# Two-layer hybrid token-mixing trunk with grouped top-two expert routing

A Trainium2 kernel in raw Bass, and a series of changes to it. Each change is traced through the code, then its result is given.

Each of the `DEPTH` layers projects the normalised input through the first six of eight weight pieces held in two alternating buffers, mixes tokens by spatial gating, attention and retention, projects the result through the last two, and then routes every token to two of sixteen experts. Expert work is cut into items of one expert pair with 64 slots per expert; the vector engine counts them and stores the layer's range in `items`, which SP, the PE, the scalar engine and the vector engine itself load into registers after `items_ready`. SP streams weights, PE runs matmuls and transposes into eight PSUM banks, and the scalar and vector engines evacuate and transform them. Semaphores order everything: `Signal.at(i, k)` turns a turn number and a count within it into the value to wait for. Turn numbers such as `g + l` and `prev + l` continue across layers, so each engine's loop bounds must agree.

## The inputs

The reference program's inputs, by name, type and shape:

~~~text
x: float32 [1, 256, 1024]
norm1: float32 [2, 1024]
w_in: float32 [2, 1024, 3072]
a_ln_g: float32 [2, 256]
a_ln_b: float32 [2, 256]
a_ws: float32 [2, 4, 128, 128]
a_bs: float32 [2, 4, 128]
ret_gn: float32 [2, 256]
w_out: float32 [2, 1024, 1024]
norm2: float32 [2, 1024]
router_g: float32 [2, 1024, 4]
router_gb: float32 [2, 4]
router_e: float32 [2, 1024, 16]
router_eb: float32 [2, 16]
w_gate: float32 [2, 16, 1024, 512]
w_up: float32 [2, 16, 1024, 512]
w_down: float32 [2, 16, 512, 1024]
final_norm: float32 [1024]
~~~

## The kernel

This version passes the check below. Parts that the changes do not touch are left out, as marked.

~~~python
import numpy as np
import concourse.bass as bass
from concourse import mybir
from contextlib import ExitStack
F32 = mybir.dt.float32
F32R = mybir.dt.float32r
I32 = mybir.dt.int32
ALU = mybir.AluOpType
ACT = mybir.ActivationFunctionType
AX = mybir.AxisListType
P = 128
D = 1024
SEQ = 256
DEPTH = 2
T = SEQ // P
DC = D // P
HD = 64
COLS = 512
HID = D // 2
HC = HID // P
A_W, B_W, C_W = D // 4, D // 2, D // 4
GROUPS, PER_GROUP = 4, 4
EXPERTS = GROUPS * PER_GROUP
PAIRS = EXPERTS // 2
SLOTS = P // 2
ROUTE = GROUPS + EXPERTS
EPS = 1e-6
NEG = -1e30
ROOT_MAGIC = float(0x5f3759df)
CONST_PARTS = [("ident", P), ("ones", P), ("logc", 3 * P), ("decay", 4 * 2 * P), ("cos", SEQ), ("sin", SEQ), ("swap", P),
# ... lines 31 to 35 left out
CONST_COLS = _n
CONST_FIRST = 2 * P
def constant_table():
    c = np.zeros((P, CONST_COLS), np.float32)
    def put(name, v):
        a, b = CONST_AT[name]
        c[:, a:b] = v.reshape(P, b - a)
    i = np.arange(P)
    put("ident", np.eye(P))
    def logc(t, s):
        d = t[:, None] - s[None, :]
        n = ((d >= 0) & (d <= 128)) * 1.0 + ((d >= 0) & (d % 4 == 0)) + ((d >= 0) & (d % 16 == 0))
        return np.where(n > 0, np.log(np.maximum(n, 1)), NEG)
# ... lines 49 to 66 left out
    put("slot", np.tile(1 + np.arange(SLOTS), (P, 1)))
    put("prio", np.tile(EXPERTS - np.arange(EXPERTS), (P, 1)))
# ... lines 69 to 71 left out
    def __init__(self, sem, turn, start=0):
        self.sem, self.turn, self.start = sem, turn, start
    def at(self, i, k):
        return i * self.turn + (k + self.start)
def hybrid_trunk(nc, x_in, norm1, w_in, a_ln_g, a_ln_b, a_ws, a_bs, ret_gn, w_out, norm2, router_g, router_gb,
                 router_e, router_eb, w_gate, w_up, w_down, final_norm, table, out):
    ctx = ExitStack()
    with ctx:
        ctx.enter_context(nc.allow_non_contiguous_dma("small parameters"))
        def sb(name, shape, dt=F32):
            return ctx.enter_context(nc.sbuf_tensor(name, shape, dt))
        def signal(name, turn, start=0):
            return Signal(ctx.enter_context(nc.semaphore(name)), turn, start)
        def settle(eng):
            eng.sem_inc(settled.sem)
        def over(name, shape, offset):
            return nc.alloc_sbuf_tensor_at(name, shape, F32R, offset=offset)
# ... lines 89 to 107 left out
        def shared(cols):
            nonlocal at
            at += cols
            return gate_b[:, at - cols:at]
# ... lines 112 to 163 left out
        psum = ctx.enter_context(nc.psum_tensor("psum", [P, 8, 512], F32))
        def C(name):
            a, b = CONST_AT[name]
            return const[:, a:b]
# ... lines 168 to 210 left out
        VSTEPS, VITEM, GSTEPS = 107, 3, 4
# ... lines 212 to 220 left out
        BQ, BK, ZA, CQK, CVG, BV = range(6)
        PIECE_BANK = (0, 2, 0, 2, 0, 0)
        PIECE_AFTER = {ZA: BQ + 1, CQK: BK + 1, CVG: ZA + 1, BV: CVG + 1}
        PIECE_COL = {BQ: 2 * A_W, BK: 2 * A_W + B_W, CQK: 2 * A_W + 3 * B_W, ZA: 0, BV: 2 * A_W + 2 * B_W,
                     CVG: 2 * A_W + 3 * B_W + 2 * C_W}
        SPLIT = {ZA: 0, CVG: 1, BV: 2, 6: 3, 7: 4}
        HI_BUFFER = {ZA: 0, CVG: 0, BV: 1, 6: 0, 7: 1}
        HI_AFTER = {CVG: ZA + 1, BV: CQK + 1, 6: CVG + 1, 7: BV + 1}
        def part_of(k):
            t, b = k // 2, k % 2
            return slice(None), slice(4 * b, 4 * b + 4), slice(t * P, (t + 1) * P)
        block = ctx.enter_context(nc.Block())
        @block.sync
        def _(sp):
            sp.dma_start(x[:], x_in.rearrange("b (t p) d -> p (b t) d", p=P)).then_inc(x_loaded.sem, 16)
            sp.wait_ge(range_zeroed.sem, 1)
            with sp.Fori(0, DEPTH) as l:
                first = sp.value_load(items[0:1, 1:2], min_val=0, max_val=4 * PAIRS * DEPTH)
                def load_piece(j, src):
                    s = j % 2
                    if j < 2:
                        sp.wait_ge(downed.sem, downed.at(first, 0))
                    else:
                        sp.wait_ge(projected.sem, projected.at(l, j - 1))
                    settle(sp)
                    sp.dma_start(piece[s], src).then_inc(piece_loaded[s].sem, 16)
                def load_halves(dst, src, loaded, used, g, q, back=0, halves=(0, 1), experts=(0, 1)):
                    for b in halves:
# ... lines 249 to 273 left out
                for n in range(2):
# ... lines 275 to 277 left out
                    load_halves(gate_w[1], gate_d, gate_loaded[1], None, None, l * PAIRS + 1, experts=(1 - n,))
                sp.wait_ge(items_ready.sem, items_ready.at(l, 1))
                settle(sp)
                last = sp.value_load(items[0:1, 1:2], min_val=PAIRS, max_val=4 * PAIRS * DEPTH)
                def pair(g):
                    return sp.snap((g & (PAIRS - 1)) + l * PAIRS)
                def load_next(g, q, back=0):
                    load_halves(up_w, up_d, up_loaded, upped, g, q, back)
                    load_halves(down_w, down_d, down_loaded, downed, g, q, back)
                def load_gate(g, o, q, halves, back=0):
                    load_halves(gate_w[o], gate_d, gate_loaded[o], gated, g, q, back, halves)
# ... lines 289 to 308 left out
        def _(pool):
            def load_mix_params(l):
                row = lambda a: a[bass.ds(l, 1), :]
                pool.dma_start(gain1[:], norm1[bass.ds(l, 1)].rearrange("l (p c) -> (l p) c", c=DC)).then_inc(gain1_loaded.sem, 16)
                pool.dma_start(ws[:], a_ws[bass.ds(l, 1)].rearrange("l g t s -> (l t) g s")).then_inc(ws_loaded.sem, 16)
                for dst, src in [
                        (bs[:], a_bs[bass.ds(l, 1)].rearrange("l g t -> (l t) g")),
                        (ln_g[:], row(a_ln_g).to_broadcast([P, A_W])),
                        (ln_b[:], row(a_ln_b).to_broadcast([P, A_W])),
                        (gn_g[:], row(ret_gn).to_broadcast([P, C_W]))]:
                    pool.dma_start(dst, src).then_inc(mix_params_loaded.sem, 16)
            load_mix_params(0)
            with pool.Fori(0, DEPTH) as l:
                step = [0]
                def link(ins):
                    step[0] += 1
                    ins.then_inc(g_step.sem, 1)
                    pool.wait_ge(g_step.sem, g_step.at(l, step[0]))
# ... lines 327 to 371 left out
                assert step[0] == GSTEPS, ("GSTEPS", step[0])
            pool.wait_ge(summed.sem, DEPTH + 1)
            pool.wait_ge(mix_params_loaded.sem, 16 * 4 * (DEPTH + 1))
            pool.wait_ge(gain1_loaded.sem, 16 * (DEPTH + 1))
            pool.wait_ge(ws_loaded.sem, 16 * (DEPTH + 1))
            pool.dma_start(za.rearrange("p t n -> p (t n)"),
                           final_norm.rearrange("(a n) -> a n", a=1).to_broadcast([P, D])).then_inc(final_loaded.sem, 16)
        @block.scalar
        def _(act):
            act.dma_start(const[:, 0:CONST_FIRST], table[:, 0:CONST_FIRST]).then_inc(ident_loaded.sem, 16)
            def square(t, dst):
                act.activation(dst[:], x[:, t, :], ACT.Square, accum_out=sumsq[:, t:t + 1]).then_inc(squared.sem, 1)
# ... lines 384 to 387 left out
            with act.Fori(0, DEPTH) as l:
                def copy_turned(bank, count):
                    t, b = bank // 2, bank % 2
                    act.wait_ge(turned.sem, turned.at(l, count))
                    act.activation(hT[:, 4 * b:4 * b + 4, t * P:(t + 1) * P], psum[:, 4 + bank, :].rearrange("p (c t) -> p c t", c=4),
                                   ACT.Copy).then_inc(turn_copied_a.sem, 1)
                def split_hi(j):
                    act.wait_ge(piece_loaded[j % 2].sem, piece_loaded[j % 2].at(l, 16 * (j // 2 + 1)))
                    if j in HI_AFTER:
                        act.wait_ge(projected.sem, projected.at(l, HI_AFTER[j]))
                    for b in range(2):
                        act.activation(piece_hi[HI_BUFFER[j]][:, 4 * b:4 * b + 4, :], piece[j % 2][:, 4 * b:4 * b + 4, :],
                                       ACT.Copy).then_inc(piece_hi_ready.sem, 1)
                def copy_piece(j, dst):
                    act.wait_ge(projected.sem, projected.at(l, j + 1))
                    act.activation(dst, psum[:, PIECE_BANK[j], :], ACT.Copy).then_inc(proj_copied_a.sem, 1)
                def exps(k):
                    act.wait_ge(masked.sem, masked.at(l, k + 1))
                    for j in range(4):
                        act.activation(scores[:, j, 0:P], scores[:, j, 0:P], ACT.Exp, bias=nmax[:, k, j:j + 1],
                                       accum_out=denom[:, k, j:j + 1])
                        ins = act.activation(scores[:, j, P:3 * P], scores[:, j, P:3 * P], ACT.Exp,
                                             bias=nmax[:, k, 4 + j:5 + j], accum_out=denom[:, k, 4 + j:5 + j])
                    ins.then_inc(exped.sem, 1)
                def copy_probs(k):
                    act.wait_ge(probs_turned.sem, probs_turned.at(l, k + 1))
                    for b in (0, 2):
                        ins = act.activation(probsT[:, k, b].rearrange("p j t -> p (j t)"), psum[:, 4 + b, :], ACT.Copy)
                    ins.then_inc(probs_copied_a.sem, 1)
# ... lines 417 to 424 left out
                act.wait_ge(gelu_arg.sem, gelu_arg.at(l, 1))
                act.activation(work1[:], work0[:], ACT.Exp, scale=-2.0 * float(np.sqrt(2.0 / np.pi))).then_inc(gelu_exp.sem, 1)
                split_hi(CVG)
                copy_piece(CQK, qkc[:, 0:2, :].rearrange("p c t -> p (c t)"))
# ... lines 429 to 451 left out
                def copy_pick(n, o):
                    act.wait_ge(pick_turned.sem, pick_turned.at(n, 1))
                    act.activation(pickT[:, o].rearrange("p t n -> p (t n)"), psum[:, 6, 0:SEQ], ACT.Copy).then_inc(pickT_ready.sem, 1)
                act.wait_ge(items_ready.sem, items_ready.at(l, 1))
                settle(act)
                first = act.value_load(items[0:1, 0:1], min_val=0, max_val=4 * PAIRS * DEPTH)
                last = act.value_load(items[0:1, 1:2], min_val=PAIRS, max_val=4 * PAIRS * DEPTH)
                copy_pick(first + l, 0)
                def item(g, o):
                    act.wait_ge(gated.sem, gated.at(g, 2))
                    act.activation(sig, psum[:, 0, :], ACT.Exp, scale=-1.0).then_inc(gate_exp.sem, 1)
                    act.wait_ge(he_turned.sem, he_turned.at(g, 1))
                    act.activation(heT.rearrange("p c n -> p (c n)"), psum[:, 0, :], ACT.Copy).then_inc(heT_ready.sem, 1)
                    copy_pick(g + l + 1, 1 - o)
                    for n in range(2):
                        act.wait_ge(downed.sem, downed.at(g, n + 1))
                        act.activation(y[:, n * COLS:(n + 1) * COLS], psum[:, 2 + n, :], ACT.Copy).then_inc(y_ready.sem, 1)
                with act.Fori(first, last, 2) as g0:
                    for o in range(2):
                        item(act.snap(g0 + o), o)
                act.wait_ge(x_added.sem, x_added.at(last, -1))
                square(0, work0)
        @block.tensor
        def _(pe):
            for used in (gated, upped, downed):
                for _ in range(used.start):
                    pe.nop().then_inc(used.sem, 1)
            ident = C("ident")
            pe.wait_ge(ident_loaded.sem, 16)
            pe.wait_ge(x_loaded.sem, 16)
            pe.wait_ge(range_zeroed.sem, 1)
            with pe.Fori(0, DEPTH) as l:
                prev = pe.value_load(items[0:1, 1:2], min_val=0, max_val=4 * PAIRS * DEPTH)
                def turn(src, t):
                    for b in range(2):
                        for c in range(4 * b, 4 * b + 4):
                            ins = pe.transpose(psum[:, 4 + 2 * t + b, (c % 4) * P:(c % 4 + 1) * P], src[:, t, c::DC], ident)
                        ins.then_inc(turned.sem, 1)
                def keep_warm(n, bank):
                    for _ in range(n):
                        pe.matmul(psum[:, bank, :], ident, C("decay")[:, 0:COLS], start=True, stop=True)
                def piece_arrived(j):
                    pe.wait_ge(piece_loaded[j % 2].sem, piece_loaded[j % 2].at(l, 16 * (j // 2 + 1)))
                def three_products(j, o, t, wait=False):
                    w = piece_hi[HI_BUFFER[j]], piece_lo[j % 2]
                    parts = ((0, 0), (1, 0), (0, 1))
                    for c in range(DC):
                        if wait and c % 4 == 0:
                            if j == 6:
                                pe.wait_ge(piece6_split.sem, piece6_split.at(l, c // 4 + 1))
                            else:
                                pe.wait_ge(piece_split.sem, piece_split.at(l, 2 * min(SPLIT[j], 3) + c // 4 + 1))
                        for n, (a, b) in enumerate(parts):
                            ins = pe.matmul(o, hT_parts[a][:, c, t * P:(t + 1) * P], w[b][:, c, :], start=(c == 0 and n == 0),
                                            stop=(c == DC - 1 and n == len(parts) - 1))
                    return ins
                def project(j, between=None):
                    w, bank = piece[j % 2], PIECE_BANK[j]
                    piece_arrived(j)
                    if j in PIECE_AFTER:
                        pe.wait_ge(proj_copied_a.sem, proj_copied_a.at(l, PIECE_AFTER[j]))
                        pe.wait_ge(proj_copied_d.sem, proj_copied_d.at(l, PIECE_AFTER[j]))
                    if j in (BQ, BK, CQK):
                        for m in range(4):
                            o = psum[:, bank + m // 2, (m % 2) * SEQ:(m % 2 + 1) * SEQ]
                            for c in range(DC):
                                if j == BQ and m == 0:
                                    pe.wait_ge(turn_copied_d.sem, turn_copied_d.at(l, c + 1))
                                ins = pe.matmul(o, w[:, c, m * P:(m + 1) * P], hT[:, c, :], start=(c == 0), stop=(c == DC - 1))
                            if m == 3:
                                ins.then_inc(projected.sem, 1)
                    else:
                        pe.wait_ge(hT_split.sem, hT_split.at(l, 1))
                        for t in range(T):
                            if t == 1 and between is not None:
                                between()
                            ins = three_products(j, psum[:, bank + t, :], t, wait=(t == 0))
                        ins.then_inc(projected.sem, 1)
                def score(k):
# ... lines 531 to 536 left out
                    for j in range(4):
                        q, kk = qkb[rows, j, :], qkb[rows, 4 + j, :]
                        pe.matmul(psum[:, 4, j * P:(j + 1) * P], q[:, 0:P], kk[:, 0:P], start=True, stop=True)
                        ins = pe.matmul(psum[:, 5 + j // 2, (j % 2) * SEQ:(j % 2 + 1) * SEQ], q[:, P:SEQ], kk,
                                        start=True, stop=True)
                    ins.then_inc(scored.sem, 1)
                def turn_probs(k):
                    pe.wait_ge(exped.sem, exped.at(l, k + 1))
                    for b in range(3):
                        for j in range(4):
                            ins = pe.transpose(psum[:, 4 + b, j * P:(j + 1) * P], scores[:, j, b * P:(b + 1) * P], ident)
                    ins.then_inc(probs_turned.sem, 1)
                def attend(k, bank):
                    pe.wait_ge(probs_copied_a.sem, probs_copied_a.at(l, k + 1))
                    pe.wait_ge(probs_copied_d.sem, probs_copied_d.at(l, k + 1))
                    for j in range(4):
                        cols = slice((2 * j + k) * HD, (2 * j + k + 1) * HD)
                        pe.matmul(psum[:, bank, j * HD:(j + 1) * HD], probsT[:, k, 0, j], vb[:, 0, cols], start=True, stop=True)
                        o = psum[:, bank, (4 + j) * HD:(5 + j) * HD]
                        pe.matmul(o, probsT[:, k, 1, j], vb[:, 0, cols], start=True, stop=False)
                        ins = pe.matmul(o, probsT[:, k, 2, j], vb[:, 1, cols], start=False, stop=True)
                    ins.then_inc(attended.sem, 1)
                def retain():
                    pe.wait_ge(decayed.sem, decayed.at(l, 1))
                    for j in range(4):
                        v = slice(j * HD, (j + 1) * HD)
                        pe.matmul(psum[:, 2, j * HD:(j + 1) * HD], scores[:, j, 0:P], vgc[:, 0, v], start=True, stop=True)
                        o = psum[:, 2, (4 + j) * HD:(5 + j) * HD]
                        pe.matmul(o, scores[:, j, P:2 * P], vgc[:, 0, v], start=True, stop=False)
                        ins = pe.matmul(o, scores[:, j, 2 * P:3 * P], vgc[:, 1, v], start=False, stop=True)
                    ins.then_inc(retained.sem, 1)
                for t in range(T):
                    pe.wait_ge(x_added.sem, x_added.at(prev, t - 1))
                    turn(x, t)
                pe.wait_ge(spread_ready.sem, spread_ready.at(l, 1))
                pe.matmul(psum[:, 3, 0:SEQ], C("ones"), spread, start=True, stop=True).then_inc(rstd_spread.sem, 1)
                project(BQ)
                pe.wait_ge(const_loaded.sem, 16)
                pe.wait_ge(ws_loaded.sem, ws_loaded.at(l, 16))
                for g in range(4):
                    ins = pe.transpose(psum[:, 7, g * P:(g + 1) * P], ws[:, g, :], ident)
                ins.then_inc(ws_turned.sem, 1)
                project(BK)
                score(0)
                project(ZA)
                turn_probs(0)
                project(CQK)
                score(1)
                pe.wait_ge(proj_copied_a.sem, proj_copied_a.at(l, CQK + 1))
                pe.wait_ge(proj_copied_d.sem, proj_copied_d.at(l, CQK + 1))
                for n in range(2):
                    ins = pe.matmul(psum[:, 2 + n, :], C("swap"), qkc[:, 2 * n:2 * n + 2, :].rearrange("p c t -> p (c t)"),
                                    start=True, stop=True)
                ins.then_inc(swapped.sem, 1)
                project(CVG)
# ... lines 592 to 594 left out
                for c in range(2):
                    if c == 1:
                        pe.wait_ge(probs_copied_a.sem, probs_copied_a.at(l, 2))
                    for tile in range(2):
                        for j in range(2):
                            rows = slice(HD * j, HD * (j + 1))
                            q, kk = rot[rows, c, :], rot[rows, 2 + c, :]
                            bank = (2, 3, 6, 7)[2 * c + j]
                            ins = pe.matmul(psum[:, bank, 0:SEQ] if tile == 0 else psum[:, bank, SEQ:SEQ + P],
                                            kk[:, tile * P:(tile + 1) * P], q[:, tile * P:], start=True, stop=True)
                ins.then_inc(inner_ready.sem, 1)
                project(BV, retain)
                pe.wait_ge(vn_ready.sem, vn_ready.at(l, 1))
                for t in range(T):
                    for g in range(4):
                        ins = pe.matmul(psum[:, 3, t * A_W + g * HD:t * A_W + (g + 1) * HD], wsT[:, g, :],
                                        za[:, t, A_W + g * HD:A_W + (g + 1) * HD], start=True, stop=True)
                ins.then_inc(spatial_done.sem, 1)
                pe.wait_ge(proj_copied_a.sem, proj_copied_a.at(l, BV + 2))
# ... lines 614 to 617 left out
                    turn(h, t)
                for n in range(2):
                    for t in range(T):
                        pe.wait_ge(turn_copied_d.sem, turn_copied_d.at(l, DC + 2 * t + 2))
                        three_products(6 + n, psum[:, 2 * t + n, :], t, wait=(t == 0)).then_inc(out_done.sem, 1)
                for t in range(T):
                    pe.wait_ge(x_mixed.sem, x_mixed.at(l, t + 1))
                    turn(x, t)
                pe.wait_ge(rw_scaled.sem, rw_scaled.at(l, 1))
                for t in range(T):
                    pe.wait_ge(turn_copied_a.sem, turn_copied_a.at(l, 2 + 2 * t))
                    for c in range(DC):
                        ins = pe.matmul(psum[:, 0, t * ROUTE:(t + 1) * ROUTE], hT[:, c, t * P:(t + 1) * P], rw[:, c, :],
                                        start=(c == 0), stop=(c == DC - 1))
                ins.then_inc(routed.sem, 1)
                keep_warm(5, 3)
                pe.wait_ge(assigned.sem, assigned.at(l, 1))
                asg = r["assign"]
                pe.matmul(psum[:, 1, 0:32], C("before"), asg[:].rearrange("p t e -> p (t e)"), start=True, stop=False)
                pe.matmul(psum[:, 1, 16:32], C("ones"), asg[:, 0, :], start=False, stop=True).then_inc(ranked.sem, 1)
                pe.matmul(psum[:, 2, 0:EXPERTS], C("ones"), asg[:, 0, :], start=True, stop=False)
                pe.matmul(psum[:, 2, 0:EXPERTS], C("ones"), asg[:, 1, :], start=False, stop=True).then_inc(ranked.sem, 1)
                pe.wait_ge(tokens_ready.sem, tokens_ready.at(l, 1))
                def gather(n, o, b):
                    for c in range(4 * b, 4 * b + 4):
                        for t in range(T):
                            ins = pe.matmul(psum[:, 4 + b, (c % 4) * P:(c % 4 + 1) * P], h[:, t, c::DC],
                                            pick[:, o, t].rearrange("p e s -> p (e s)"), start=(t == 0), stop=(t == T - 1))
                    ins.then_inc(gathered.sem, 1)
                def turn_pick(n, o):
                    pe.wait_ge(picked.sem, picked.at(n, 2))
                    for t in range(T):
                        ins = pe.transpose(psum[:, 6, t * P:(t + 1) * P], pickw[:, o, t].rearrange("p e s -> p (e s)"), ident)
                    ins.then_inc(pick_turned.sem, 1)
                def item(g, u, o):
                    for bank, w, loaded, turn_of, done in ((0, gate_w[o], gate_loaded[o], u, gated), (1, up_w, up_loaded, g, upped)):
                        for c in range(DC):
                            if c % 4 == 0:
                                if bank == 0:
                                    pe.wait_ge(xT_ready.sem, xT_ready.at(g + l, c // 4 + 1))
                                pe.wait_ge(loaded[c // 4].sem, loaded[c // 4].at(turn_of, loaded[0].turn))
                            for e in range(2):
                                ins = pe.matmul(psum[e * SLOTS:(e + 1) * SLOTS, bank, :], xT[:, o, c, e * SLOTS:(e + 1) * SLOTS],
                                                w[:, e, c, :], start=(c == 0), stop=(c == DC - 1))
                            if c % 4 == 3:
                                ins.then_inc(done.sem, 1)
                    n = g + l + 1
                    pe.wait_ge(picked.sem, picked.at(n, 1))
                    gather(n, 1 - o, 0)
                    pe.wait_ge(he_ready.sem, he_ready.at(g, 1))
                    for c in range(HC):
                        ins = pe.transpose(psum[:, 0, c * P:(c + 1) * P], he[:, c::HC], ident)
                    ins.then_inc(he_turned.sem, 1)
                    gather(n, 1 - o, 1)
                    pe.wait_ge(x_added.sem, x_added.at(g, 0))
                    turn_pick(n, 1 - o)
                    pe.wait_ge(heT_ready.sem, heT_ready.at(g, 1))
                    for n2 in range(2):
                        pe.wait_ge(down_loaded[n2].sem, down_loaded[n2].at(g, 32))
                        for c in range(HC):
                            for e in range(2):
                                ins = pe.matmul(psum[e * SLOTS:(e + 1) * SLOTS, 2 + n2, :], heT[:, c, e * SLOTS:(e + 1) * SLOTS],
                                                down_w[:, e, c, n2 * COLS:(n2 + 1) * COLS], start=(c == 0), stop=(c == HC - 1))
                        ins.then_inc(downed.sem, 1)
                    pe.wait_ge(pickT_ready.sem, pickT_ready.at(n, 1))
                    for n2 in range(2):
                        pe.wait_ge(y_ready.sem, y_ready.at(g, n2 + 1))
                        for t in range(T):
                            pe.wait_ge(x_added.sem, x_added.at(g, 2 * n2 + t - 1))
                            pe.matmul(psum[:, 6 + t, :], pickT[:, o, t, :], y[:, n2 * COLS:(n2 + 1) * COLS],
                                      start=True, stop=True).then_inc(scattered.sem, 1)
                pe.wait_ge(picked.sem, picked.at(prev + l, 1))
                gather(None, 0, 0)
                gather(None, 0, 1)
                turn_pick(prev + l, 0)
                pe.wait_ge(items_ready.sem, items_ready.at(l, 1))
                settle(pe)
                first = pe.value_load(items[0:1, 0:1], min_val=0, max_val=4 * PAIRS * DEPTH)
                last = pe.value_load(items[0:1, 1:2], min_val=PAIRS, max_val=4 * PAIRS * DEPTH)
                with pe.Fori(first, last, 2) as g0:
                    u = pe.snap(g0 >> 1)
                    item(g0, u, 0)
                    item(pe.snap(g0 + 1), u, 1)
        @block.vector
        def _(dve):
            V = nc.vector
            def inverse_roots(m, link):
                link(V.tensor_scalar(half_bits[:, 0:m], meansq[:, 0:m].bitcast(I32), 1, None, ALU.logical_shift_right))
                link(V.tensor_scalar(guess_bits[:, 0:m], half_bits[:, 0:m], -1.0, ROOT_MAGIC, ALU.mult, ALU.add))
                y0 = guess_bits[:, 0:m].bitcast(F32)
                for n in range(3):
                    link(V.scalar_tensor_tensor(newton[:, 0:m], y0, -0.5, meansq[:, 0:m], ALU.mult, ALU.mult))
                    link(V.tensor_tensor(newton[:, 0:m], newton[:, 0:m], y0, ALU.mult))
                    ins = V.scalar_tensor_tensor(rstd[:, 0:m], newton[:, 0:m], 1.5, y0, ALU.add, ALU.mult)
                    if n < 2:
                        link(ins)
                    y0 = rstd[:, 0:m]
                return ins
            V.memset(last_f[:], 0.0).then_inc(v_item.sem, 1)
            V.memset(items[:], 0).then_inc(range_zeroed.sem, 1)
            for k in range(x_added.start):
                V.memset(more[:, k:k + 1], 0.0).then_inc(x_added.sem, 1)
            def square():
                V.tensor_tensor_reduce(out=h[:, 1, :], in0=x[:, 1, :], in1=x[:, 1, :], scale=1.0, scalar=0.0,
                                       op0=ALU.mult, op1=ALU.add, accum_out=sumsq[:, 1:2]).then_inc(summed.sem, 1)
# ... lines 723 to 726 left out
            with dve.Fori(0, DEPTH) as l:
                step = [0]
                def link(ins):
                    step[0] += 1
                    ins.then_inc(v_step.sem, 1)
                    dve.wait_ge(v_step.sem, v_step.at(l, step[0]))
                def split_lo(j, b):
                    part = slice(None), slice(4 * b, 4 * b + 4)
                    dve.wait_ge(piece_hi_ready.sem, piece_hi_ready.at(l, 2 * SPLIT[j] + b + 1))
                    V.tensor_tensor(piece_lo[j % 2][part], piece[j % 2][part], piece_hi[HI_BUFFER[j]][part].bitcast(F32),
                                    ALU.subtract).then_inc(piece_split.sem, 1)
                def copy_piece(j, dst):
                    dve.wait_ge(projected.sem, projected.at(l, j + 1))
                    V.tensor_copy(dst, psum[:, PIECE_BANK[j] + 1, :]).then_inc(proj_copied_d.sem, 1)
                def mask(k):
# ... lines 742 to 751 left out
                    link(V.tensor_reduce(nmax[:, k, 0:4], scores[:, :, 0:P], AX.X, ALU.max, negate=True))
                    V.tensor_reduce(nmax[:, k, 4:8], scores[:, :, P:3 * P], AX.X, ALU.max, negate=True).then_inc(masked.sem, 1)
                def copy_probs(k):
                    dve.wait_ge(probs_turned.sem, probs_turned.at(l, k + 1))
                    V.tensor_copy(probsT[:, k, 1].rearrange("p j t -> p (j t)"), psum[:, 5, :]).then_inc(probs_copied_d.sem, 1)
                def store_attention(k, bank):
                    link(V.reciprocal(rdenom[:, k, :], denom[:, k, :]))
                    dve.wait_ge(attended.sem, attended.at(l, k + 1))
                    dst = h[:, :, A_W:A_W + B_W].rearrange("p t (j e d) -> p t j e d", e=2, d=HD)[:, :, :, k, :]
                    V.tensor_tensor(dst, psum[:, bank, :].rearrange("p (t j d) -> p t j d", t=T, j=4),
                                    rdenom[:, k, :].rearrange("p (t j) -> p t j", t=T).unsqueeze(3).to_broadcast([P, T, 4, HD]),
                                    ALU.mult).then_inc(attn_stored.sem, 1)
                def pick_next(n, col, o, between=None):
                    def plink(k, ins):
                        ins.then_inc(v_pick.sem, 1)
                        dve.wait_ge(v_pick.sem, v_pick.at(n, k))
                    cols = slice(0, 2) if isinstance(col, int) else bass.ds(col, 2)
                    for t in range(T):
                        ins = V.tensor_tensor(pick[:, o, t], C("slot").unsqueeze(1).to_broadcast([P, 2, SLOTS]),
                                              r["rank"][:, t, cols].unsqueeze(2).to_broadcast([P, 2, SLOTS]), ALU.is_equal)
                        if t == 0:
                            plink(1, ins)
                    ins.then_inc(picked.sem, 1)
                    dve.wait_ge(picked.sem, picked.at(n, 1))
                    if between is not None:
                        between()
                    for t in range(T):
                        ins = V.tensor_tensor(pickw[:, o, t], pick[:, o, t],
                                              r["cw"][:, t, cols].unsqueeze(2).to_broadcast([P, 2, SLOTS]), ALU.mult)
                        if t == 0:
                            plink(2, ins)
                    ins.then_inc(picked.sem, 1)
                    rk = r["rank"][:, :, cols]
                    plink(3, V.tensor_scalar(rk, rk, -float(SLOTS), None, ALU.add))
                def copy_tokens(n, o):
                    for b in range(2):
                        dve.wait_ge(gathered.sem, gathered.at(n, b + 1))
                        V.tensor_tensor(xT[:, o, 4 * b:4 * b + 4, :], psum[:, 4 + b, :].rearrange("p (c s) -> p c s", c=4),
                                        gain2[:, 4 * b:4 * b + 4].unsqueeze(2).to_broadcast([P, 4, P]), ALU.mult).then_inc(xT_ready.sem, 1)
# ... lines 791 to 893 left out
                for n in range(2):
                    for t in range(T):
                        dve.wait_ge(out_done.sem, out_done.at(l, n * T + t + 1))
                        xs = x[:, t, n * COLS:(n + 1) * COLS]
                        ins = V.tensor_tensor(xs, psum[:, 2 * t + n, :], xs, ALU.add)
                        if n == 0:
# ... lines 900 to 907 left out
                R = {k: t[:] for k, t in r.items()}
                def both(op):
                    op(0)
                    link(op(1))
                both(lambda t: V.scalar_tensor_tensor(r["logit"][:, t, :], psum[:, 0, t * ROUTE:(t + 1) * ROUTE], rstd[:, t:t + 1],
                                                      rb[:], ALU.mult, ALU.add))
                gl = r["logit"][:, :, 0:GROUPS]
                link(V.tensor_reduce(R["gmax"], gl, AX.X, ALU.max))
                V.tensor_tensor(R["gsh"], gl, r["gmax"][:].to_broadcast([P, T, 4]), ALU.subtract)
                both(lambda t: V.scalar_tensor_tensor(r["geq"][:, t, :], r["logit"][:, t, 0:GROUPS], r["gmax"][:, t, :],
                                                      C("prio")[:, 0:GROUPS], ALU.is_equal, ALU.mult))
                link(V.tensor_reduce(R["gp"], R["geq"], AX.X, ALU.max))
                link(V.tensor_tensor(R["goh"], R["geq"], r["gp"][:].to_broadcast([P, T, 4]), ALU.is_equal))
                link(V.tensor_scalar(R["gpen"], R["goh"], -NEG, NEG, ALU.mult, ALU.add))
# ... lines 922 to 924 left out
                for m, eq, pr, oh, sel in (("m1", "eq1", "p1", "oh1", "sel"), ("m2", "eq2", "p2", "oh2", "sel2")):
                    if sel == "sel2":
                        link(V.scalar_tensor_tensor(R["sel2"], R["oh1"], 3 * NEG, R["sel"], ALU.mult, ALU.add))
                    link(V.tensor_reduce(R[m], R[sel], AX.X, ALU.max))
                    both(lambda t: V.scalar_tensor_tensor(r[eq][:, t, :], r[sel][:, t, :], r[m][:, t, :], C("prio"),
                                                          ALU.is_equal, ALU.mult))
                    link(V.tensor_reduce(R[pr], R[eq], AX.X, ALU.max))
                    link(V.tensor_tensor(R[oh], R[eq], r[pr][:].to_broadcast([P, T, EXPERTS]), ALU.is_equal))
                V.tensor_tensor(R["assign"], R["oh1"], R["oh2"], ALU.add).then_inc(assigned.sem, 1)
                V.tensor_tensor(R["d"], R["m2"], R["m1"], ALU.subtract).then_inc(route_args.sem, 1)
                dve.wait_ge(assigned.sem, assigned.at(l, 1))
                dve.wait_ge(ranked.sem, ranked.at(l, 1))
                link(V.scalar_tensor_tensor(R["rank"], psum[:, 1, 0:32].rearrange("p (t e) -> p t e", t=T), 1.0, R["assign"],
                                            ALU.add, ALU.mult))
                def combine_weights():
                    dve.wait_ge(route_exps.sem, route_exps.at(l, 1))
                    V.tensor_scalar(R["e1"], R["e"], 1.0, None, ALU.add)
                    link(V.tensor_reduce(R["gsum"], R["gexp"], AX.X, ALU.add))
                    V.reciprocal(R["gw"], R["gsum"])
                    link(V.reciprocal(R["w1"], R["e1"]))
                    link(V.tensor_tensor(R["w1"], R["w1"], R["gw"], ALU.mult))
                    V.tensor_tensor(R["cw"], R["oh1"], r["w1"][:].to_broadcast([P, T, EXPERTS]), ALU.mult)
                    link(V.tensor_tensor(R["w2"], R["w1"], R["e"], ALU.mult))
                    link(V.tensor_tensor(R["t1"], R["oh2"], r["w2"][:].to_broadcast([P, T, EXPERTS]), ALU.mult))
                    link(V.tensor_tensor(R["cw"], R["cw"], R["t1"], ALU.add))
                pick_next(prev + l, 0, 0, combine_weights)
                dve.wait_ge(ranked.sem, ranked.at(l, 2))
                link(V.tensor_reduce(fullest[:], psum[:, 2, 0:EXPERTS], AX.X, ALU.max))
                V.tensor_copy(items[:, 0:1], last_f[:])
                for k in range(3):
                    ins = V.tensor_scalar(more[:, k:k + 1], fullest[:], SLOTS * (k + 1) + 0.5, float(PAIRS), ALU.is_gt, ALU.mult)
                link(ins)
                link(V.tensor_reduce(more_sum[:], more[:], AX.X, ALU.add))
                link(V.scalar_tensor_tensor(last_f[:], last_f[:], float(PAIRS), more_sum[:], ALU.add, ALU.add))
                V.tensor_copy(items[:, 1:2], last_f[:]).then_inc(items_ready.sem, 1)
                assert step[0] == VSTEPS, ("VSTEPS", step[0])
                dve.wait_ge(items_ready.sem, items_ready.at(l, 1))
                settle(dve)
                first = dve.value_load(items[0:1, 0:1], min_val=0, max_val=4 * PAIRS * DEPTH)
                last = dve.value_load(items[0:1, 1:2], min_val=PAIRS, max_val=4 * PAIRS * DEPTH)
                copy_tokens(first + l, 0)
                def item(g, o):
                    istep = [0]
                    def ilink(ins):
                        istep[0] += 1
                        ins.then_inc(v_item.sem, 1)
                        dve.wait_ge(v_item.sem, v_item.at(g, istep[0] + 1))
                    pick_next(g + l + 1, dve.snap(((g + 1) & (PAIRS - 1)) * 2), 1 - o)
                    dve.wait_ge(gate_exp.sem, gate_exp.at(g, 1))
                    ilink(V.tensor_scalar(sig, sig, 1.0, None, ALU.add))
                    ilink(V.reciprocal(sig, sig))
                    ilink(V.tensor_tensor(sig, sig, psum[:, 0, :], ALU.mult))
                    dve.wait_ge(upped.sem, upped.at(g, 2))
                    V.tensor_tensor(he, sig, psum[:, 1, :], ALU.mult).then_inc(he_ready.sem, 1)
                    copy_tokens(g + l + 1, 1 - o)
                    for n in range(2):
                        for t in range(T):
                            k = 2 * n + t
                            dve.wait_ge(scattered.sem, scattered.at(g, k + 1))
                            xs = x[:, t, n * COLS:(n + 1) * COLS]
                            V.tensor_tensor(xs, psum[:, 6 + t, :], xs, ALU.add).then_inc(x_added.sem, 1)
                    dve.wait_ge(x_added.sem, x_added.at(g, 4))
                    assert istep[0] == VITEM, ("VITEM", istep[0])
                with dve.Fori(first, last, 2) as g0:
                    for o in range(2):
                        item(dve.snap(g0 + o), o)
                square()
            step = [0]
            def link(ins):
                step[0] += 1
                ins.then_inc(v_last.sem, 1)
                dve.wait_ge(v_last.sem, step[0])
            dve.wait_ge(squared.sem, squared.at(DEPTH, 1))
            dve.wait_ge(summed.sem, summed.at(DEPTH, 1))
            link(V.tensor_scalar(meansq[:, 0:T], sumsq[:], 1.0 / D, EPS, ALU.mult, ALU.add))
            link(inverse_roots(T, link))
            dve.wait_ge(final_loaded.sem, 16)
            for t in range(T):
                V.scalar_tensor_tensor(h[:, t, :], x[:, t, :], rstd[:, t:t + 1], za.rearrange("p t n -> p (t n)"),
                                       ALU.mult, ALU.mult).then_inc(out_ready.sem, 1)
NAMES = ["x", "norm1", "w_in", "a_ln_g", "a_ln_b", "a_ws", "a_bs", "ret_gn", "w_out", "norm2", "router_g", "router_gb",
         "router_e", "router_eb", "w_gate", "w_up", "w_down", "final_norm"]
def kernel(**inputs):
    import concourse.bacc as bacc
    from concourse.bass_utils import run_bass_kernel_spmd as run
    nc = bacc.Bacc("TRN2", target_bir_lowering=False, num_devices=1)
    arrays, args = {}, []
    for name in NAMES:
        a = np.ascontiguousarray(inputs[name])
        arrays[f"in_{name}"] = a
        args.append(nc.dram_tensor(f"in_{name}", a.shape, mybir.dt.from_np(a.dtype), kind="ExternalInput").ap())
    arrays["table"] = constant_table()
    args.append(nc.dram_tensor("table", (P, CONST_COLS), F32, kind="ExternalInput").ap())
    args.append(nc.dram_tensor("out", (1, SEQ, D), F32, kind="ExternalOutput").ap())
# ... lines 1019 to 1021 left out
~~~

## The check

Each version is built for the chip and then run in the instruction-level simulator with its race detector on. The run must end, and the outputs must be finite and agree with the reference within bounds. A version can fail by a data race (a PSUM bank conflict among them), a semaphore race, a deadlock, NaN or inf, wrong values, a read of memory that it has not written, or a refusal by the build. The simulator fills memory that was never written with NaN and refuses most reads of bytes that still belong to an earlier tile.

## Change 1, to the kernel above

~~~diff
--- before.py
+++ after.py
@@ -630,7 +630,6 @@
                         ins = pe.matmul(psum[:, 0, t * ROUTE:(t + 1) * ROUTE], hT[:, c, t * P:(t + 1) * P], rw[:, c, :],
                                         start=(c == 0), stop=(c == DC - 1))
                 ins.then_inc(routed.sem, 1)
-                keep_warm(5, 3)
                 pe.wait_ge(assigned.sem, assigned.at(l, 1))
                 asg = r["assign"]
                 pe.matmul(psum[:, 1, 0:32], C("before"), asg[:].rearrange("p t e -> p (t e)"), start=True, stop=False)
@@ -689,12 +688,11 @@
                 pe.wait_ge(picked.sem, picked.at(prev + l, 1))
                 gather(None, 0, 0)
                 gather(None, 0, 1)
-                turn_pick(prev + l, 0)
                 pe.wait_ge(items_ready.sem, items_ready.at(l, 1))
                 settle(pe)
-                first = pe.value_load(items[0:1, 0:1], min_val=0, max_val=4 * PAIRS * DEPTH)
                 last = pe.value_load(items[0:1, 1:2], min_val=PAIRS, max_val=4 * PAIRS * DEPTH)
-                with pe.Fori(first, last, 2) as g0:
+                turn_pick(prev + l, 0)
+                with pe.Fori(prev, last, 2) as g0:
                     u = pe.snap(g0 >> 1)
                     item(g0, u, 0)
                     item(pe.snap(g0 + 1), u, 1)
@@ -985,7 +983,7 @@
                             V.tensor_tensor(xs, psum[:, 6 + t, :], xs, ALU.add).then_inc(x_added.sem, 1)
                     dve.wait_ge(x_added.sem, x_added.at(g, 4))
                     assert istep[0] == VITEM, ("VITEM", istep[0])
-                with dve.Fori(first, last, 2) as g0:
+                with dve.Fori(prev, last, 2) as g0:
                     for o in range(2):
                         item(dve.snap(g0 + o), o)
                 square()
~~~

The change drops the `keep_warm(5, 3)` call, moves `turn_pick(prev + l, 0)` behind the tensor engine's `items_ready` wait, and starts the tensor and vector item loops from `prev` instead of `first`. Two things are to be checked: whether `prev` equals `items[0:1, 0:1]` in every layer on both engines, and whether the later `turn_pick` still raises `pick_turned` without a circular wait through `copy_pick` or `items_ready`.

The PE reads `prev` at the top of each layer from `items[0:1, 1:2]`. The vector engine fills that cell from `last_f`, and one layer later copies the same `last_f` into `items[:, 0:1]` ahead of the line that adds `float(PAIRS)` and `more_sum` to it. In layer 0 both are 0 from the memsets. So the PE's `prev` is the old `first`. On the vector engine `pick_next(prev + l, 0, 0, combine_weights)` opens the layer's turn and the first item opens `g + l + 1`; with one call per turn, `prev` and `first` are one number there too.

The vector engine's path to `items_ready` is untouched: it needs `ranked` at 2, which the PE raises ahead of its wait, and the end of `pick_next`, which raises `picked` twice. The later `turn_pick` therefore finds `picked` 2 met and raises `pick_turned`. `copy_pick(first + l, 0)` waits for that behind the scalar engine's own `items_ready`, so the chain runs one way. The dropped matmuls wrote bank 3 and raised nothing; `item` restarts that bank with `start=(c == 0)`.

Verdict: it passes the check.

Result: the version passed the check.

## Change 2, to the kernel above

This one passes the check and is taken as given; a later change starts from it.

~~~diff
--- before.py
+++ after.py
@@ -630,7 +630,7 @@
                         ins = pe.matmul(psum[:, 0, t * ROUTE:(t + 1) * ROUTE], hT[:, c, t * P:(t + 1) * P], rw[:, c, :],
                                         start=(c == 0), stop=(c == DC - 1))
                 ins.then_inc(routed.sem, 1)
-                keep_warm(5, 3)
+                keep_warm(3, 3)
                 pe.wait_ge(assigned.sem, assigned.at(l, 1))
                 asg = r["assign"]
                 pe.matmul(psum[:, 1, 0:32], C("before"), asg[:].rearrange("p t e -> p (t e)"), start=True, stop=False)
@@ -947,22 +947,25 @@
                     link(V.tensor_tensor(R["w2"], R["w1"], R["e"], ALU.mult))
                     link(V.tensor_tensor(R["t1"], R["oh2"], r["w2"][:].to_broadcast([P, T, EXPERTS]), ALU.mult))
                     link(V.tensor_tensor(R["cw"], R["cw"], R["t1"], ALU.add))
-                pick_next(prev + l, 0, 0, combine_weights)
-                dve.wait_ge(ranked.sem, ranked.at(l, 2))
-                link(V.tensor_reduce(fullest[:], psum[:, 2, 0:EXPERTS], AX.X, ALU.max))
-                V.tensor_copy(items[:, 0:1], last_f[:])
-                for k in range(3):
-                    ins = V.tensor_scalar(more[:, k:k + 1], fullest[:], SLOTS * (k + 1) + 0.5, float(PAIRS), ALU.is_gt, ALU.mult)
-                link(ins)
-                link(V.tensor_reduce(more_sum[:], more[:], AX.X, ALU.add))
-                link(V.scalar_tensor_tensor(last_f[:], last_f[:], float(PAIRS), more_sum[:], ALU.add, ALU.add))
-                V.tensor_copy(items[:, 1:2], last_f[:]).then_inc(items_ready.sem, 1)
+                def count_items():
+                    dve.wait_ge(ranked.sem, ranked.at(l, 2))
+                    link(V.tensor_reduce(fullest[:], psum[:, 2, 0:EXPERTS], AX.X, ALU.max))
+                    V.tensor_copy(items[:, 0:1], last_f[:])
+                    for k in range(3):
+                        ins = V.tensor_scalar(more[:, k:k + 1], fullest[:], SLOTS * (k + 1) + 0.5, float(PAIRS), ALU.is_gt, ALU.mult)
+                    link(ins)
+                    link(V.tensor_reduce(more_sum[:], more[:], AX.X, ALU.add))
+                    link(V.scalar_tensor_tensor(last_f[:], last_f[:], float(PAIRS), more_sum[:], ALU.add, ALU.add))
+                    V.tensor_copy(items[:, 1:2], last_f[:]).then_inc(items_ready.sem, 1)
+                def after_pick():
+                    count_items()
+                    combine_weights()
+                pick_next(prev + l, 0, 0, after_pick)
                 assert step[0] == VSTEPS, ("VSTEPS", step[0])
+                copy_tokens(prev + l, 0)
                 dve.wait_ge(items_ready.sem, items_ready.at(l, 1))
                 settle(dve)
-                first = dve.value_load(items[0:1, 0:1], min_val=0, max_val=4 * PAIRS * DEPTH)
                 last = dve.value_load(items[0:1, 1:2], min_val=PAIRS, max_val=4 * PAIRS * DEPTH)
-                copy_tokens(first + l, 0)
                 def item(g, o):
                     istep = [0]
                     def ilink(ins):
@@ -985,7 +988,7 @@
                             V.tensor_tensor(xs, psum[:, 6 + t, :], xs, ALU.add).then_inc(x_added.sem, 1)
                     dve.wait_ge(x_added.sem, x_added.at(g, 4))
                     assert istep[0] == VITEM, ("VITEM", istep[0])
-                with dve.Fori(first, last, 2) as g0:
+                with dve.Fori(prev, last, 2) as g0:
                     for o in range(2):
                         item(dve.snap(g0 + o), o)
                 square()
~~~

## Change 3, on top of change 2

~~~diff
--- before.py
+++ after.py
@@ -489,7 +489,7 @@
                         ins.then_inc(turned.sem, 1)
                 def keep_warm(n, bank):
                     for _ in range(n):
-                        pe.matmul(psum[:, bank, :], ident, C("decay")[:, 0:COLS], start=True, stop=True)
+                        pe.matmul(psum[:, bank, :], ident, piece[0][:, 0, :], start=True, stop=True)
                 def piece_arrived(j):
                     pe.wait_ge(piece_loaded[j % 2].sem, piece_loaded[j % 2].at(l, 16 * (j // 2 + 1)))
                 def three_products(j, o, t, wait=False):
@@ -630,7 +630,6 @@
                         ins = pe.matmul(psum[:, 0, t * ROUTE:(t + 1) * ROUTE], hT[:, c, t * P:(t + 1) * P], rw[:, c, :],
                                         start=(c == 0), stop=(c == DC - 1))
                 ins.then_inc(routed.sem, 1)
-                keep_warm(3, 3)
                 pe.wait_ge(assigned.sem, assigned.at(l, 1))
                 asg = r["assign"]
                 pe.matmul(psum[:, 1, 0:32], C("before"), asg[:].rearrange("p t e -> p (t e)"), start=True, stop=False)
@@ -689,12 +688,11 @@
                 pe.wait_ge(picked.sem, picked.at(prev + l, 1))
                 gather(None, 0, 0)
                 gather(None, 0, 1)
-                turn_pick(prev + l, 0)
                 pe.wait_ge(items_ready.sem, items_ready.at(l, 1))
                 settle(pe)
-                first = pe.value_load(items[0:1, 0:1], min_val=0, max_val=4 * PAIRS * DEPTH)
                 last = pe.value_load(items[0:1, 1:2], min_val=PAIRS, max_val=4 * PAIRS * DEPTH)
-                with pe.Fori(first, last, 2) as g0:
+                turn_pick(prev + l, 0)
+                with pe.Fori(prev, last, 2) as g0:
                     u = pe.snap(g0 >> 1)
                     item(g0, u, 0)
                     item(pe.snap(g0 + 1), u, 1)
~~~

The change gives `keep_warm` a `piece[0]` operand, removes its call after `routed`, moves `turn_pick(prev + l, 0)` behind the tensor engine's `items_ready` wait, and starts that loop from `prev`. Two things are to be checked: whether `turn_pick` in its new place keeps `picked`, `pick_turned` and `items_ready` free of a circular wait, and whether `prev` equals the start that the scalar engine reads from `items`.

In the version it starts from, the vector engine raises `picked` 1, then `items_ready` inside `count_items`, then `picked` 2 after `combine_weights`. `count_items` waits for `ranked` 2, which the PE raises before its two gathers. So `items_ready` can be raised with `turn_pick` still ahead of the PE. `turn_pick` then waits for `picked` 2, which rests on `route_exps`. The scalar engine must already raise `route_exps` ahead of `copy_pick`, since `copy_pick` waits for `pick_turned`, and that has always followed `picked` 2. `copy_tokens(prev + l, 0)` needs `gathered` 1 and 2, both issued before the PE's wait. No link leads back from `pick_turned` to `items_ready`.

The scalar engine's start is `items[0:1, 0:1]`, a copy of `last_f` taken before `more_sum` is added. The PE's `prev` is `items[0:1, 1:2]` loaded at the top of the layer, which is `last_f` as the previous layer left it, or 0 from the memset. They are equal, and both ranges end at the same `last`. The `keep_warm` body loses its call after `routed`, whose products in bank 3 `item` overwrites; no other call is printed, so nothing shown streams `piece[0]`.

Verdict: it passes the check.

Result: the version passed the check.

## Change 4, on top of change 3

~~~diff
--- before.py
+++ after.py
@@ -568,8 +568,10 @@
                 for t in range(T):
                     pe.wait_ge(x_added.sem, x_added.at(prev, t - 1))
                     turn(x, t)
+                keep_warm(2, 0)
                 pe.wait_ge(spread_ready.sem, spread_ready.at(l, 1))
                 pe.matmul(psum[:, 3, 0:SEQ], C("ones"), spread, start=True, stop=True).then_inc(rstd_spread.sem, 1)
+                keep_warm(1, 0)
                 project(BQ)
                 pe.wait_ge(const_loaded.sem, 16)
                 pe.wait_ge(ws_loaded.sem, ws_loaded.at(l, 16))
@@ -630,6 +632,7 @@
                         ins = pe.matmul(psum[:, 0, t * ROUTE:(t + 1) * ROUTE], hT[:, c, t * P:(t + 1) * P], rw[:, c, :],
                                         start=(c == 0), stop=(c == DC - 1))
                 ins.then_inc(routed.sem, 1)
+                keep_warm(3, 3)
                 pe.wait_ge(assigned.sem, assigned.at(l, 1))
                 asg = r["assign"]
                 pe.matmul(psum[:, 1, 0:32], C("before"), asg[:].rearrange("p t e -> p (t e)"), start=True, stop=False)
~~~

The change adds `keep_warm(2, 0)` and `keep_warm(1, 0)` around the `rstd_spread` matmul and `keep_warm(3, 3)` after `routed`, all streaming `piece[0]`. Two things are to be checked: whether `piece[0]` is known to be loaded when the two early calls read it ahead of `piece_arrived`, and whether nothing can overwrite the bytes of `piece[0]` while the call after `routed` reads them.

SP fills `piece[0]` through `load_piece`, 128 rows of 8 × 512 fp32 or 2 MiB, and the DMA adds 16 to `piece_loaded[0].sem`. The PE waits for that count in `piece_arrived(0)`, the first wait inside `project(BQ)`. In layer 0 the waits ahead of `keep_warm(2, 0)` are `ident_loaded`, `x_loaded`, `range_zeroed` and `x_added`. `x_loaded` belongs to an earlier DMA of the same queue and says nothing of a later one: by the Trainium skill's page "DMA: Bandwidth & Descriptors", only the full 16 means that a DMA's data has landed, and here the 16 on `x_loaded` is the earlier DMA's. `load_piece` waits for `downed.at(first, 0)`, which fits bytes shared with `down_w`; with `first` 0 no item has run, and no earlier load has filled them. The first matmul streams unwritten memory. `keep_warm(1, 0)` repeats the fault.

The call after `routed` also reads these bytes without a wait of its own, while the PE's `down_loaded` wait stands behind it in `item`; the early call precedes it on the PE.

A chip would not be harmed by the early read: `project(BQ)` overwrites bank 0 with `start=(c == 0)`.

Verdict: it reads memory that it has not written, or goes out of bounds.

Result: the version read memory that it had not written, or went out of bounds.

~~~text
RuntimeError: Attempt to read data for sbuf tensor down_w (id: 12) accessed memory that's uninitialized
~~~
